# A change to a kernel

A Trainium2 kernel in raw Bass. Each change is traced through the code before it is run; then its result is given, and at the end why.

## The inputs

From the reference program:

~~~python
D_MODEL = 1024
BATCH = 1
SEQ = 256
DEPTH = 2
N_A_LAYERS = DEPTH // 2
N_B_LAYERS = DEPTH - N_A_LAYERS
RMS_EPS = 1e-6
RET_HEADS = D_MODEL // 256
RET_QK_DIM = D_MODEL // RET_HEADS
RET_V_DIM = 2 * D_MODEL // RET_HEADS
RET_IN_WIDTH = 6 * D_MODEL
RET_CHUNK = 128
RET_ROT_BASE = 10000.0
GN_EPS = 1e-6
ATT_HEADS = 16
ATT_HEAD_DIM = D_MODEL // ATT_HEADS
DIL_GROUPS = ((128, 1), (512, 4), (2048, 16))
N_GROUPS = 3
ATT_BLOCK = 128
ROPE_THETA = 500000.0
ROPE_DIMS = ATT_HEAD_DIM // 4
Q_WIDTH = N_GROUPS * ATT_HEADS * ATT_HEAD_DIM
D_FF = 2816
CONV_WIDTH = 3
MEM_LEN = 256
EPS = 1e-6
GLA_HEADS = 4
GLA_DV = 96
GLA_DK = 48
GLA_QK = GLA_HEADS * GLA_DK
GLA_WIDTH = GLA_HEADS * GLA_DV
GLA_GATE_RANK = 16
GLA_TAU = 16.0
GLA_CHUNK = 64
CONV_WIDTH_2 = 256
CONV_K = 3
MLA_HEADS = 6
MLA_NOPE = 64
MLA_ROPE = 32
MLA_V = 64
MLA_Q_RANK = 256
MLA_KV_RANK = 256
MLA_WIDTH = MLA_HEADS * MLA_V
ROPE_BASE = 10000.0
Q_BLOCK = 128
D_MIX = GLA_WIDTH + CONV_WIDTH_2 + MLA_WIDTH
def setup_inputs(seed=0):
    out = dict(first_inputs(seed))
    for name, value in second_inputs(seed + 1).items():
        if name != "x":
            out[name + "_2"] = value
    return out
def setup_inputs(seed=0):
    import zlib
    import numpy as np
    out = dict(_drawn_inputs(seed))
    spreads = {}
    factors = {'kv_norm': 3.264,
     'norm_ffn_post': 2.89,
     'ffn_conv_b': 2.833,
     'norm_mix_2': 4.492,
     'gla_b_gate_2': 44.078,
     'gla_norm_2': 64.0,
     'mla_q_norm_2': 8.0,
     'mla_kv_norm_2': 8.0,
     'norm_xattn_2': 29.041,
     'norm_mem_2': 27.652,
     'norm_final_2': 7.945}
    for name, (base, spread) in spreads.items():
        noise = np.random.default_rng([zlib.crc32(name.encode()), seed]).standard_normal(out[name].shape)
        drawn = base * np.exp(spread * noise) if base else spread * noise
        out[name] = __import__('jax').numpy.asarray(drawn.astype(out[name].dtype))
    for name, factor in factors.items():
        out[name] = (out[name] * factor).astype(out[name].dtype)
    return out
~~~

## The kernel

This version passes the check below. Parts that the changes do not touch are left out, as marked.

~~~python
from contextlib import ExitStack
import numpy as np
import concourse.bass as bass
from concourse import mybir
ALU = mybir.AluOpType
ACT = mybir.ActivationFunctionType
F32 = mybir.dt.float32
F32R = mybir.dt.float32r
I32 = mybir.dt.int32
AX_X = mybir.AxisListType.X
P = 128
SEQ = 256
NT = SEQ // P
D = 1024
KD = D // P
DEPTH = 2
RET_HEADS, RET_QK, RET_V = 4, 256, 512
# ... lines 18 to 22 left out
ORDER = (0, 2, 1)
assert all(d == 1 or d % NT == 0 for w, d in GROUPS)
DIL_KEYS = tuple(SEQ if d == 1 else P for w, d in GROUPS)
# ... lines 26 to 42 left out
EPS = 1e-6
# ... lines 44 to 54 left out
def weight_blocks():
    r = np.arange
    blocks = []
    for h in range(RET_HEADS):
        blocks.append(("block", "ret_w_in", 0, np.concatenate([r(RET_QK) + h * RET_QK, r(RET_QK) + D + h * RET_QK]), r(KD)))
        blocks.append(("block", "ret_w_in", 0, r(RET_V) + 2 * D + h * RET_V, r(KD)))
        blocks.append(("block", "ret_w_in", 0, r(RET_V) + 4 * D + h * RET_V, r(KD)))
    blocks.append(("out", "ret_w_out", 0, r(D), r(RET_KT)))
    def ffn(layer):
        for i in range(FF_TILES):
            cols = np.concatenate([r(P) + i * P + half * D_FF for half in range(2)])
            blocks.append(("block", "ffn_w_up", layer, cols, r(KD)))
            if i % 2 and i > 1:
                blocks.append(("out", "ffn_w_down", layer, r(D), r(2) + i - 3))
        blocks.append(("out", "ffn_w_down", layer, r(D), r(2) + 2 * (UPS - 1)))
# ... lines 70 to 76 left out
    blocks.append(("out", "att_w_o", 0, r(D), r(KD)))
# ... lines 78 to 81 left out
    for l in range(DEPTH):
# ... lines 83 to 91 left out
        blocks.append(("out", "w_out_2", l, r(D), np.array(MIX_TILES)))
# ... lines 93 to 95 left out
        blocks.append(("out", "mem_wo_2", l, r(D), r(MEM_H)))
    return blocks
def chunk_plan():
    chunks, starts, at = [], [], 0
# ... lines 100 to 144 left out
    after = (same & (tok[:, None] > tok[None, :])).astype(f)
# ... lines 146 to 148 left out
def hybrid_stack(nc, x_in, wstream, cols_d, rows_in, gate_in, mem_in, pos_in, ident_d, ret_in, dil_in, sec_in, out):
# ... lines 150 to 153 left out
    with ctx:
# ... lines 155 to 161 left out
        x = sb("x", [P, NT, D])
        xn = sb("xn", [P, NT, D])
# ... lines 164 to 169 left out
        gain_row = sb("gain_row", [P, D])
# ... lines 171 to 178 left out
        sq_sum, rstd, var_eps, half = stat[:, 0:8], stat[:, 8:16], stat[:, 16:24], stat[:, 24:32]
# ... lines 180 to 187 left out
        x_var, ffn_eps = stat[:, 88:90], stat[:, 90:92]
        warm, warm_v = stat[:, 76:77], stat[:, 77:78]
        mem_sq, mem_rstd = stat[:, 72:74], stat[:, 74:76]
        pair = ctx.enter_context(nc.psum_tensor("pair", [P, 2, 2, 512], F32))
        bank = ctx.enter_context(nc.psum_tensor("bank", [P, 4, 512], F32))
# ... lines 193 to 249 left out
        upto, after = tables[:, 384:512], tables[:, 512:640]
# ... lines 251 to 253 left out
        memx = [cut(7000, NT, D), cut(9400, NT, D)]
# ... lines 255 to 264 left out
        half_summed = sem("half_summed")
# ... lines 266 to 271 left out
        hi_ready, lo_ready, chunk_used = sem("hi_ready"), sem("lo_ready"), sem("chunk_used")
# ... lines 273 to 275 left out
        ssq_ready, var_ready, rstd_ready = sem("ssq_ready"), sem("var_ready"), sem("rstd_ready")
# ... lines 277 to 279 left out
        rstd_step = sem("rstd_step")
        x_ready, post_ready = sem("x_ready"), sem("post_ready")
# ... lines 282 to 287 left out
        ffn_eps_ready = sem("ffn_eps_ready")
# ... lines 289 to 303 left out
        class Walk:
            def __init__(self):
                self.chunk = self.block = 0
                self.n = {}
                self.by = [{"a": 0, "v": 0}, {"a": 0, "v": 0}]
            def up(self, what, k=1):
                self.n[what] = self.n.get(what, 0) + k
                return self.n[what]
            def at(self, what):
                return self.n.get(what, 0)
# ... lines 314 to 325 left out
        post_scratch = cut(10000, NT, D)
# ... lines 327 to 332 left out
        def _(sp):
# ... lines 334 to 337 left out
            for c, cuts in enumerate(FIRST_PARTS):
# ... lines 339 to 364 left out
        def _(pool):
# ... lines 366 to 368 left out
            pool.memset(half, -0.5).then_inc(pool_init, 1)
# ... lines 370 to 372 left out
            def inverse_root(out, n, signal, key):
                pool.wait_ge(rstd_step, w.up("step"))
                pool.tensor_tensor(out, var_eps[:, 0:n], half[:, 0:n], ALU.pow).then_inc(signal, 1)
                pool.wait_ge(signal, w.up(key))
            def rsqrt(done, count, sums, out, scale, signal=rstd_ready, key="rstd", eps=EPS):
                n = sums.shape[1]
                pool.wait_ge(done, count)
                pool.tensor_scalar(var_eps[:, 0:n], sums, scale, eps, ALU.mult, ALU.add).then_inc(rstd_step, 1)
                inverse_root(out, n, signal, key)
            def x_rsqrt():
                for t in range(NT):
                    rsqrt(x_ssq, w.up("x_ssq"), x_sq[:, t:t + 1], x_rstd[:, t:t + 1], 1.0 / D, x_rstd_ready, "x_rstd")
            def ffn_rsqrt():
                for t in range(NT):
                    pool.wait_ge(x_ssq, w.up("x_ssq"))
                    pool.tensor_scalar(x_var[:, t:t + 1], x_sq[:, t:t + 1], 1.0 / D, EPS, ALU.mult, ALU.add).then_inc(rstd_step, 1)
                    pool.wait_ge(rstd_step, w.up("step"))
                    pool.tensor_tensor(x_rstd[:, t:t + 1], x_var[:, t:t + 1], half[:, 0:1], ALU.pow).then_inc(x_rstd_ready, 1)
                    w.up("x_rstd")
                pool.tensor_scalar(ffn_eps[:, 0:1], x_var[:, 0:1], EPS, None, ALU.mult).then_inc(ffn_eps_ready, 1)
                pool.tensor_scalar(ffn_eps[:, 1:2], x_var[:, 1:2], D * EPS, None, ALU.mult).then_inc(ffn_eps_ready, 1)
                pool.wait_ge(ffn_eps_ready, w.up("ffn_eps", NT))
            def post_rsqrt(eps=(EPS, D * EPS)):
                rsqrt(ssq_ready, w.up("ssq"), sq_sum[:, 0:1], rstd[:, 0:1], 1.0 / D, eps=eps[0])
                pool.wait_ge(ssq_ready, w.up("ssq", 2))
                pool.tensor_scalar(var_eps[:, 0:1], sq_sum[:, 1:2], sq_sum[:, 2:3], eps[1], ALU.add, ALU.add).then_inc(rstd_step, 1)
                inverse_root(rstd[:, 1:2], 1, rstd_ready, "rstd")
            raw_eps = (ffn_eps[:, 0:1], ffn_eps[:, 1:2])
            def scale_gates(l, first, last):
                for i in range(first, last):
                    pool.wait_ge(gv_ready, l * (FF_TILES - 1) + i)
                    pool.tensor_tensor(f_gate[i % 2], f_u[i % 2][:, 0, :], rstd_row[:, :], ALU.mult).then_inc(gate_scaled, 1)
            def load_gain(row):
                pool.dma_start(gain_row[:, :], rows_in[row].partition_broadcast(P)).then_inc(gain_in, 16)
            x_rsqrt()
            load_gain(0)
            for _ in range(RET_HEADS):
                rsqrt(var_ready, w.up("var"), sq_sum[:, 0:NT], rstd[:, 0:NT], 1.0)
            post_rsqrt()
            pool.wait_ge(x_ready, w.up("x", NT))
            load_gain(1)
            ffn_rsqrt()
            pool.wait_ge(masked, 2 * RET_HEADS)
            pool.dma_start(tables[:, 0:NT * DIL_W + 2 * DIL_ROPE], dil_in).then_inc(tables_in, 16)
            scale_gates(0, 1, FF_TILES - 1)
            post_rsqrt(raw_eps)
# ... lines 419 to 421 left out
            post_rsqrt()
# ... lines 423 to 429 left out
            rsqrt(mem_ssq, NT, mem_sq, mem_rstd, 1.0 / D, mem_rstd_ready, "mem_rstd")
# ... lines 431 to 438 left out
            post_rsqrt(raw_eps)
            for l in range(DEPTH):
                x_rsqrt()
                rsqrt(ssq_ready, w.up("ssq", 2 * NT), sq_sum[:, 0:2 * NT], rstd[:, 0:2 * NT], 1.0 / RANK)
                rsqrt(var_ready, w.up("var"), sq_sum[:, 0:NT * GLA_H], rstd[:, 0:NT * GLA_H], 1.0 / GLA_DV)
# ... lines 444 to 447 left out
                for f in range(2):
                    pool.tensor_scalar(c_o[:, f, :], c_u[:, f, :], cols[:, cw + f * 3 + 2:cw + f * 3 + 3], None, ALU.mult).then_inc(conv_pool, 1)
                    for i, sh in ((1, 1), (0, 2)):
# ... lines 451 to 454 left out
                        pool.tensor_tensor(c_o[:, f, sh:SEQ], c_o[:, f, sh:SEQ], c_tap[:, 0:SEQ - sh], ALU.add).then_inc(conv_pool, 1)
# ... lines 456 to 470 left out
        def _(pe):
            w = Walk()
            def product(out_ap, lhi, llo, rhi, rlo, first, last):
                pe.matmul(out_ap, lhi, rhi, start=first, stop=False, skip_group_check=True)
                pe.matmul(out_ap, lhi, rlo, start=False, stop=False, skip_group_check=True)
                return pe.matmul(out_ap, llo, rhi, start=False, stop=last, skip_group_check=True)
# ... lines 477 to 487 left out
            def tokens(reader, hi, lo, k0=0, lhs_ready=None, between=(), tile=in_order):
                p = begin_block(reader)
                name, layer, cs, ks = chunks[w.chunk]
# ... lines 491 to 494 left out
                while k < left:
                    c = w.chunk
                    pe.wait_ge(lo_ready, c + 1)
                    slot = c % RING
                    for s in range(len(ks)):
# ... lines 500 to 506 left out
                        if s == len(ks) - 1:
                            mm.then_inc(chunk_used, 1)
                        if s % 2 and between:
                            between.pop(0)()
                    w.chunk += 1
            def features(reader, hi, lo, k0=0, lhs_ready=None, between=()):
                p = begin_block(reader)
                between = list(between)
                for k in range(0, KD, 4):
                    c = w.chunk
# ... lines 517 to 519 left out
                    for s in range(4):
# ... lines 521 to 530 left out
                        if s == 3:
                            mm.then_inc(chunk_used, 1)
                        if s % 2 and between:
                            between.pop(0)()
                    w.chunk += 1
            def up_tile(lhs_ready=None, between=(), merged=True):
                p = begin_block("v")
                between = list(between)
                c = w.chunk
                pe.wait_ge(lo_ready, c + 1)
                slot = c % RING
                for k in range(KD):
# ... lines 543 to 548 left out
                            mm = product(pair[:, p, f, 0:SEQ], whi[:, slot, sl], wlo[:, slot, sl], ahi[:, k, :], alo[:, k, :], k == 0, k == KD - 1)
                            continue
                        pe.matmul(pair[:, p, f, :], whi[:, slot, sl], both, start=k == 0, stop=k == KD - 1, skip_group_check=True)
                        mm = pe.matmul(pair[:, p, f, SEQ:2 * SEQ], wlo[:, slot, sl], ahi[:, k, :], start=False, stop=k == KD - 1, skip_group_check=True)
                    if k == KD - 1:
                        mm.then_inc(chunk_used, 1)
                    if k % 2 and between:
                        between.pop(0)()
                w.chunk += 1
            def to_model(hi, lo, tiles, first, last, into=None, between=(), tile_ready=None):
                between = list(between)
                c = w.chunk
                pe.wait_ge(lo_ready, c + 1)
                slot = c % RING
                if into is None:
                    into = [bank[:, 2 * t:2 * t + 2, :] for t in range(NT)]
                todo = [(s, nb, t) for s in range(len(tiles)) for nb in range(2) for t in range(NT)]
                if last:
                    todo.sort(key=lambda i: (i[2], i[2] * i[1]))
                for i, (s, nb, t) in enumerate(todo):
                    if tile_ready is not None and nb == 0 and t == 0:
                        tile_ready(s)
                    k = tiles[s]
                    sl = slice(s * D + nb * 512, s * D + (nb + 1) * 512)
                    tk = slice(t * P, (t + 1) * P)
                    mm = product(into[t][:, nb, :], hi[:, k, tk], lo[:, k, tk], whi[:, slot, sl],
                                 wlo[:, slot, sl], first and s == 0, last and s == len(tiles) - 1)
                    if last and i in (len(todo) // 2 - 1, 3 * len(todo) // 4 - 1):
                        mm.then_inc(half_summed, 1)
                    if i == len(todo) - 1:
                        mm.then_inc(chunk_used, 1)
                    if (i + 1) % 4 == 0 and between:
                        between.pop(0)()
                w.chunk += 1
            sums_read = []
            def summed_in_pairs():
                into, sums_read[:] = [], []
                for t in range(NT):
                    p = begin_block("v")
                    into.append(pair[:, p, :, :])
                    sums_read.append((drained_v[p], w.by[p]["v"]))
                return into
            def nothing():
                pass
            def turn(src, ks, dst):
                for i, k in enumerate(ks):
# ... lines 595 to 601 left out
            def added(t, k):
# ... lines 603 to 621 left out
            def turn_rows(x_there, filler=(0, 0, 0), dst=None):
                base = w.at("turn")
                for t in range(NT):
                    for k in range(KD):
                        if k == 0 and filler[t]:
                            keep_warm(bank[:, 0, t * P:(t + 1) * P] if dst is None else dst, filler[t])
                        x_there(t, k)
                        mm = pe.transpose(bank[:, k // 2, (k % 2 * NT + t) * P:(k % 2 * NT + t + 1) * P],
                                          x[:, t, k * P:(k + 1) * P], ident[:, :])
                        if t == NT - 1 and k % 2:
                            mm.then_inc(turned, 1)
                w.up("turn", KD // 2)
                if filler[2]:
                    keep_warm(next_pair(), filler[2])
                return lambda a, b: pe.wait_ge(turned_lo, base + (b + 1) // 2)
            def mem_turn(l, half):
                p = begin_block("v")
                if half == 0:
                    pe.wait_ge(mem_normed, NT * (l + 1))
                for g in range(2):
                    for i in range(2):
                        k = 4 * half + 2 * g + i
# ... lines 644 to 667 left out
            ready = turn_rows(loaded)
# ... lines 669 to 694 left out
            for h in range(RET_HEADS):
                features("v", ahi, alo, lhs_ready=ready, between=() if h else [nothing, nothing, nothing, spread_rows])
                if h:
                    ret_scores(h - 1)
                tokens("a", ahi, alo)
                p = (w.block - 1) % 2
                r_vpair[h] = (p, w.by[p]["a"])
                if h:
                    ret_mix(h - 1)
                tokens("a", ahi, alo)
                if h:
                    ret_turn(h - 1)
            into = summed_in_pairs()
            base = w.at("turn") - 2 * (RET_HEADS - 1)
            last = RET_HEADS - 1
            follow = {0: lambda: ret_scores(last), 1: lambda: ret_mix(last), 3: lambda: ret_turn(last)}
            for i in range(RET_KT // 2):
                pe.wait_ge(turned_lo, base + i + 1)
                to_model(bhi, blo, (2 * i, 2 * i + 1), i == 0, i == RET_KT // 2 - 1, into)
                follow.get(i, nothing)()
            def ffn(l):
                ready = turn_rows(added, ((14, 5, 7) if l else (15, 6, 7)))
                base = w.at("gv")
                for j in range(UPS + 1):
                    if j < UPS:
                        up_tile(ready if j == 0 else None)
                        up_tile(between=() if j else [spread_rows], merged=j < UPS - 1)
                    if l and j == MEM_AT:
                        mem_turn(0, 0)
                    if j:
                        i = j - 1
                        to_model(bhi, blo, (2 * (i % 4), 2 * (i % 4) + 1), i == 0, i == UPS - 1,
                                 tile_ready=lambda s: pe.wait_ge(gv_lo, base + 2 * i + s + 1))
                    if l and j == MEM_AT:
                        mem_turn(0, 1)
                w.up("gv", FF_TILES)
            ffn(0)
            def dil_turn(b):
                pe.wait_ge(roped, 4 * (b + 1))
# ... lines 734 to 772 left out
            def dil_mix(b, h, filler=0):
# ... lines 774 to 781 left out
                for qt in range(NT):
                    todo = [(g, kt) for g in ORDER for kt in (range(NT) if DIL_KEYS[g] == SEQ else (qt,))]
                    for a, (g, kt) in enumerate(todo):
                        i = h * NG + g
                        at = qt * DIL_W + a * P
                        mm = pe.matmul(bank[:, 3, qt * ATT_HD:(qt + 1) * ATT_HD], pt[:, at:at + P],
                                       v[:, kt, i * ATT_HD:(i + 1) * ATT_HD], start=a == 0, stop=a == len(todo) - 1)
                mm.then_inc(mixed, 1)
            def dil_oturn(b, filler=0):
                keep_warm(bank[:, 2, 0:P], filler)
                pe.wait_ge(head_done, 2 * (b + 1))
                if b:
                    pe.wait_ge(o_split, b)
                for t in range(NT):
                    mm = pe.transpose(bank[:, 3, (2 + t) * P:(3 + t) * P], d_o[:, t, b * P:(b + 1) * P], ident[:, :])
                mm.then_inc(o_turned, 1)
            aside = next_pair()
            keep_warm(aside, 14)
            pe.wait_ge(post_ready, 1 + 3)
            ready = turn_rows(added, (6, 0, 10), aside)
            d_vpair = {}
            for b in range(PAIRS):
                at = {i: nothing for i in range(12)}
                if b == 0:
                    at[3] = spread_phases
                if b:
                    c = b - 1
                    at[2] = lambda c=c: dil_turn(c)
                    at[4] = lambda c=c: dil_scores(c, 0)
                    at[7] = lambda c=c: dil_pturn(c, 0)
                    at[9] = lambda c=c: (dil_mix(c, 0), dil_scores(c, 1))
                if b >= 2:
                    at[0] = lambda c=b - 2: dil_pturn(c, 1)
                    at[2] = lambda c=b - 2: (dil_mix(c, 1), dil_turn(c + 1))
                    at[5] = lambda c=b - 2: dil_oturn(c)
                steps = [at[i] for i in range(12)]
                tokens("a", bhi, blo, lhs_ready=ready if b == 0 else None, between=steps[0:4], tile=by_phase)
                tokens("a", bhi, blo, between=steps[4:8], tile=by_phase)
# ... lines 820 to 824 left out
            c = PAIRS - 1
            dil_pturn(c - 1, 1)
            into = summed_in_pairs()
            steps = [lambda: (dil_mix(c - 1, 1), dil_turn(c)), lambda: dil_scores(c, 0), lambda: dil_oturn(c - 1), lambda: dil_pturn(c, 0),
                     lambda: (dil_mix(c, 0, 8), dil_scores(c, 1)),
                     lambda: (dil_pturn(c, 1, 6), dil_mix(c, 1, 8), dil_oturn(c, 6), keep_warm(bank[:, 2, 0:P], 9))]
            for i in range(KD // 2):
                pe.wait_ge(o_split, 2 * (i + 1))
                to_model(bhi, blo, (KD + 2 * i, KD + 2 * i + 1), i == 0, i == KD // 2 - 1, into, steps[2 * i:2 * i + 2])
            ffn(1)
            def drained(reader):
                p = (w.block - 1) % 2
                return ({"a": drained_a, "v": drained_v}[reader][p], w.by[p][reader])
            for l in range(DEPTH):
                ready = []
                def turn_first():
                    if l == 0:
                        pe.wait_ge(post_ready, 2 * (1 + 3))
                    else:
                        pe.wait_ge(mem_lo, 4 * l)
                    ready.append(turn_rows(summed if l else added))
                rows_there = None if l == 0 else lambda a, b: pe.wait_ge(mem_lo, 4 * (l - 1) + b // 2)
                features("a", bhi, blo, k0=KD, lhs_ready=rows_there, between=[nothing, nothing, turn_first])
                ready = ready[0]
                tokens("v", ahi, alo, lhs_ready=ready, between=[spread_rows])
                pe.wait_ge(spread_out, w.at("spread"))
                cn_done = drained("v")
                tokens("a", ahi, alo)
                gqk_done = drained("a")
                pe.wait_ge(*cn_done)
                turn(m_cn, (0, 1), bank[:, 0, :])
                turn(m_cn, (2, 3), bank[:, 1, :])
                cn_turned = w.up("turn", 2)
                ga, gd = 7 * l, 14 * l
                def gla_rank():
# ... lines 860 to 869 left out
                def gla_sums():
# ... lines 871 to 874 left out
                    for h in range(GLA_H):
                        for i, c in enumerate((1, 2)):
# ... lines 877 to 880 left out
                def gla_turn():
                    pe.wait_ge(gla_act, ga + 5)
                    pe.wait_ge(gla_dve, gd + 5)
                    for s, src in enumerate((g_E1, g_E2)):
# ... lines 885 to 923 left out
                def mla_turn(h):
                    if h == 0:
                        pe.wait_ge(roped, 4 * PAIRS + 4 * (l + 1))
                    for s, src in enumerate((m_q, m_k)):
# ... lines 928 to 977 left out
                for i, k in enumerate(range(0, KD, 2)):
# ... lines 979 to 983 left out
                ready = []
                tokens("a", bhi, blo, k0=KD, between=[nothing, lambda: ready.append(turn_rows(summed))])
                w.up("x_rstd", NT)
                ready = ready[0]
# ... lines 988 to 1016 left out
                for half in range(2):
                    for i in range(2):
                        c = w.chunk + i
                        pe.wait_ge(lo_ready, c + 1)
                        for s in range(4):
                            k = 4 * i + s
                            if half == 0 and s % 2 == 0:
                                ready(k, k + 2)
                            for f in range(2):
                                sl = slice(s * 512 + (2 * half + f) * P, s * 512 + (2 * half + f + 1) * P)
                                mm = product(pair[:, p_q, half, f * SEQ:(f + 1) * SEQ], whi[:, c % RING, sl], wlo[:, c % RING, sl],
                                             ahi[:, k, :], alo[:, k, :], k == 0 and f == 0, k == KD - 1)
                        if half == 1:
                            mm.then_inc(chunk_used, 1)
                        elif i == 1:
                            mm.then_inc(q_half, 1)
                        if half == 1 and i == 0:
# ... lines 1034 to 1036 left out
                w.chunk += 2
# ... lines 1038 to 1069 left out
            assert w.chunk == NCH
        @block.scalar
        def _(act):
# ... lines 1073 to 1076 left out
            def first_hi(c, i):
# ... lines 1078 to 1081 left out
                if b == CW:
                    act.wait_ge(part_hi, part_count(c, a))
                    act.activation(warm, half[:, 0:1], ACT.Copy).then_inc(hi_ready, 1)
            def split_hi(c):
                while split[0] <= min(c + RING, NCH - 1):
                    n = split[0]
                    act.wait_ge(w_landed[n % RAW], 16 * (n // RAW + 1))
                    if n >= RING:
                        act.wait_ge(chunk_used, n - RING + 1)
                    act.activation(whi[:, n % RING, 0:width[n]], raw[:, n % RAW, 0:width[n]], ACT.Copy).then_inc(hi_ready, 1)
                    split[0] += 1
            def used(k):
                for _ in range(k):
                    split_hi(w.chunk)
                    w.chunk += 1
                act.wait_ge(chunk_used, w.chunk)
            def passed():
                w.chunk += 1
                act.wait_ge(chunk_used, w.chunk)
            def catch_up():
                split_hi(w.chunk - 1)
            def row_square(t, wait):
                wait(t)
                act.activation(xn[:, t, :], x[:, t, :], ACT.Square, accum_out=x_sq[:, t:t + 1]).then_inc(x_ssq, 1)
            def row_squares(wait):
                for t in range(NT):
                    row_square(t, wait)
            def added(t):
                act.wait_ge(x_ready, w.up("x"))
            def post_squares(in_pairs=False):
                first, last = (pair[:, w.next_block("v")[0], :, :] if in_pairs else bank[:, 2 * t:2 * t + 2, :] for t in range(NT))
                scratch = post_scratch[:, :, :].rearrange("p t (n c) -> p t n c", n=2)
                act.wait_ge(half_summed, w.up("half"))
                act.activation(scratch[:, 0, :, :], first, ACT.Square, accum_out=sq_sum[:, 0:1]).then_inc(ssq_ready, 1)
                act.wait_ge(half_summed, w.up("half"))
                act.activation(scratch[:, 1, 0, :], last[:, 0, :], ACT.Square, accum_out=sq_sum[:, 1:2]).then_inc(ssq_ready, 1)
                w.chunk += 1
                act.wait_ge(chunk_used, w.chunk)
                act.activation(scratch[:, 1, 1, :], last[:, 1, :], ACT.Square, accum_out=sq_sum[:, 2:3]).then_inc(ssq_ready, 1)
            def turn_out(dst, tiles, gain, src=None):
                g = w.up("turn") - 1
                act.wait_ge(turned, g + 1)
                for i, k in enumerate(tiles):
                    for hi, gcol in zip(dst, gain):
                        mm = act.activation(hi[0][:, hi[1] + k, :], src[:, i * SEQ:(i + 1) * SEQ], ACT.Copy,
                                            scale=1.0 if gcol is None else cols[:, gcol + k:gcol + k + 1])
                mm.then_inc(turned_hi, 1)
            def rows_out(dst, gain):
                for g in range(KD // 2):
                    turn_out(dst, (2 * g, 2 * g + 1), gain, bank[:, g, :])
            def read_block(dst, cs=None, func=ACT.Copy, scale=None):
                p, n, _ = w.next_block("a")
                wd = 512 if cs is None else cs
                if scale is None:
                    ins = act.activation(dst, pair[:, p, :, 0:wd], func)
                else:
# ... lines 1138 to 1140 left out
            def spread_row(squared=False):
                act.wait_ge(rstd_spread, w.up("spread"))
                if squared:
                    act.activation(rstd_sq, bank[:, 0, 0:SEQ], ACT.Square).then_inc(act_step, 1)
# ... lines 1145 to 1192 left out
            post_squares(in_pairs=True)
            def mem_out(l, half):
                p, n, _ = w.next_block("v")
                for g in range(2):
                    act.wait_ge(mem_turned, w.up("mem"))
                    for i in range(2):
                        k = 4 * half + 2 * g + i
# ... lines 1200 to 1209 left out
            def ffn(l):
                split_hi(w.chunk - 2)
                row_square(0, added)
                rows_out([(ahi, 0)], [COLS["norm_ffn_pre"] + l * KD])
                row_square(1, added)
# ... lines 1215 to 1218 left out
                for i in range(FF_TILES):
# ... lines 1220 to 1240 left out
                    if l and i == 3:
                        act.wait_ge(mem_in_sem, 16)
                        for t in range(NT):
                            act.activation(post_scratch[:, t, :], memx[0][:, t, :], ACT.Square, accum_out=mem_sq[:, t:t + 1]).then_inc(mem_ssq, 1)
# ... lines 1245 to 1269 left out
            row_squares(added)
# ... lines 1271 to 1274 left out
            def dil_exp(b, h):
                n = 2 * b + h
                act.wait_ge(max_ready, n + 1)
                for qt, sl in enumerate((slice(0, DIL_W), slice(DIL_W, 2 * DIL_W))):
                    act.activation(d_p[n % 2][:, sl], d_p[n % 2][:, sl], ACT.Exp, bias=nmx[:, qt:qt + 1],
                                   scale=ATT_HD ** -0.5, accum_out=den[:, qt:qt + 1]).then_inc(exp_done, 1)
# ... lines 1281 to 1322 left out
            post_squares(in_pairs=True)
# ... lines 1324 to 1326 left out
            def summed(t):
                if t == 1:
                    w.chunk += 1
                p, n, _ = w.next_block("v")
                act.wait_ge(drained_v[p], n)
            for l in range(DEPTH):
                row_squares(added if l == 0 else summed)
# ... lines 1334 to 1347 left out
                for s in range(2):
                    for t in range(NT):
                        i = s * NT + t
                        sl = slice(s * RANK, (s + 1) * RANK)
                        act.activation(m_cn[:, t, sl], pair[:, p, t, sl], ACT.Square, scale=x_rstd[:, t:t + 1], accum_out=sq_sum[:, i:i + 1]).then_inc(ssq_ready, 1)
# ... lines 1353 to 1416 left out
                def mla(g):
# ... lines 1418 to 1424 left out
                    if 0 <= g - 1 < MLA_H:
                        h = g - 1
                        act.wait_ge(max_ready, mla_at(l) + h + 1)
                        for qt, sl in enumerate((slice(0, P), slice(P, 384))):
                            act.activation(m_p[h % 2][:, sl], m_p[h % 2][:, sl], ACT.Exp, bias=nmx[:, qt:qt + 1],
                                           scale=MQK ** -0.5, accum_out=den[:, qt:qt + 1]).then_inc(exp_done, 1)
                def mix_out(g):
                    tiles, gains = mix_tiles[g]
                    act.wait_ge(turned, w.up("turn"))
                    for i in range(2):
                        ins = act.activation(bhi[:, tiles[i], :], bank[:, g, i * SEQ:(i + 1) * SEQ], ACT.Copy,
                                             scale=1.0 if gains[i] is None else cols[:, gains[i]:gains[i] + 1])
# ... lines 1437 to 1464 left out
                split_hi(w.chunk)
# ... lines 1466 to 1476 left out
                def mem_exp(h):
# ... lines 1478 to 1481 left out
                    for t in range(NT):
                        act.activation(e_p[h % 2][:, t, :], bank[:, h % 2, t * MEM_LEN:(t + 1) * MEM_LEN], ACT.Exp,
                                       bias=nmx[:, t:t + 1], scale=q_scale[:, t:t + 1], accum_out=den[:, t:t + 1]).then_inc(exp_done, 1)
# ... lines 1485 to 1496 left out
                split_hi(w.chunk - 2)
# ... lines 1498 to 1522 left out
        def _(dve):
# ... lines 1524 to 1532 left out
            def used(k):
                for _ in range(k):
                    split_lo(w.chunk)
                    w.chunk += 1
                dve.wait_ge(chunk_used, w.chunk)
            def passed():
                w.chunk += 1
                dve.wait_ge(chunk_used, w.chunk)
            def catch_up():
                split_lo(w.chunk - 1)
            def step(ins):
                ins.then_inc(dve_step, 1)
                dve.wait_ge(dve_step, w.up("step"))
            def low_half(lo, src, hi, gcol):
                if gcol is None:
                    return dve.tensor_tensor(lo, src, hi.bitcast(F32), ALU.subtract)
                return dve.scalar_tensor_tensor(lo, src, cols[:, gcol:gcol + 1], hi.bitcast(F32), ALU.mult, ALU.subtract)
            def turn_out(dst, tiles, gain, src):
                dve.wait_ge(turned_hi, w.up("turn"))
                for i, k in enumerate(tiles):
                    for (hi, lo, k0), gcol in zip(dst, gain):
                        ins = low_half(lo[:, k0 + k, :], src[:, i * SEQ:(i + 1) * SEQ], hi[:, k0 + k, :],
                                       None if gcol is None else gcol + k)
                ins.then_inc(turned_lo, 1)
            def rows_out(dst, gain):
                for g in range(KD // 2):
# ... lines 1559 to 1565 stand in the diff
                for t in range(NT):
                    if in_pairs:
                        p, n, _ = w.next_block("v")
                        sums.append(pair[:, p, :, :])
                        done.append((drained_v[p], n))
                    else:
                        sums.append(bank[:, 2 * t:2 * t + 2, :])
                base = w.up("post", 1 if in_pairs else 3) - (1 if in_pairs else 3)
                if not in_pairs:
# ... lines 1575 to 1588 stand in the diff
                dve.scalar_tensor_tensor(x[:, 1, 0:D // 2], xn[:, 1, 0:D // 2], rstd[:, 1:2], x[:, 1, 0:D // 2], ALU.mult, ALU.add).then_inc(x_half, 1)
                dve.wait_ge(*done[1])
                dve.scalar_tensor_tensor(x[:, 1, D // 2:D], xn[:, 1, D // 2:D], rstd[:, 1:2], x[:, 1, D // 2:D], ALU.mult, ALU.add).then_inc(x_ready, 1)
            def add_product():
                xh = x[:, :, :].rearrange("p t (n c) -> p t n c", n=2)
                p, n, _ = w.next_block("v")
                dve.wait_ge(half_summed, w.up("half"))
                dve.tensor_tensor(xh[:, 0, :, :], xh[:, 0, :, :], pair[:, p, :, :], ALU.add).then_inc(drained_v[p], 1)
                p, n, _ = w.next_block("v")
                dve.wait_ge(half_summed, w.up("half"))
                dve.tensor_tensor(xh[:, 1, 0, :], xh[:, 1, 0, :], pair[:, p, 0, :], ALU.add).then_inc(x_half, 1)
                w.chunk += 1
                dve.wait_ge(chunk_used, w.chunk)
                dve.tensor_tensor(xh[:, 1, 1, :], xh[:, 1, 1, :], pair[:, p, 1, :], ALU.add).then_inc(drained_v[p], 1)
            def mem_scale(l):
                for t in range(NT):
                    dve.tensor_scalar(memx[l][:, t, :], memx[l][:, t, :], mem_rstd[:, t:t + 1], None, ALU.mult).then_inc(mem_normed, 1)
            def mem_out(l, half):
                p, n, _ = w.next_block("v")
                for g in range(2):
                    dve.wait_ge(mem_hi, w.up("mem"))
                    for i in range(2):
                        k = 4 * half + 2 * g + i
                        ins = low_half(blo[:, KD + k, :], pair[:, p, g, i * SEQ:(i + 1) * SEQ], bhi[:, KD + k, :], COLS["norm_mem_2"] + l * KD + k)
# ... lines 1613 to 1619 left out
            def first_lo(c, i):
# ... lines 1621 to 1624 left out
                if b == CW:
                    dve.wait_ge(part_lo, n)
                    dve.tensor_copy(warm_v, half[:, 0:1]).then_inc(lo_ready, 1)
# ... lines 1628 to 1639 left out
            def rotate(h):
# ... lines 1641 to 1651 left out
                dve.tensor_tensor(o[:, :, SEQ:512], r_c[:, :, SEQ:512], r_s[:, :, 0:SEQ], ALU.add).then_inc(rotated, 1)
# ... lines 1653 to 1658 left out
            def ret_norm(h, g_at):
# ... lines 1660 to 1666 left out
                dve.tensor_copy(sq_sum[:, 0:NT], mv[:, :, 1]).then_inc(var_ready, 1)
                dve.wait_ge(rstd_ready, w.up("rstd"))
                if h:
                    dve.wait_ge(turned, w.at("turn"))
                for t in range(NT):
                    dve.tensor_scalar(r_z[:, t, :], bank[:, 1 + t, :], mv[:, t, 0:1], rstd[:, t:t + 1], ALU.subtract, ALU.mult).then_inc(dve_step, 1)
# ... lines 1673 to 1708 left out
            add_post(in_pairs=True)
            def rope_angles():
# ... lines 1711 to 1718 left out
                c2 = float(np.float32(np.float32((2 * np.pi - c1) * 2 ** 21).round() / 2 ** 21))
                c3 = float(np.float32(2 * np.pi - c1 - c2))
                step(dve.tensor_scalar(turns, ang, float(1 / (2 * np.pi)), magic, ALU.mult, ALU.add))
                step(dve.tensor_scalar(turns, turns, magic, None, ALU.subtract))
                for part in (c1, c2, c3):
                    step(dve.scalar_tensor_tensor(ang, turns, -part, ang, ALU.mult, ALU.add))
# ... lines 1725 to 1727 left out
                dve.tensor_scalar(tmp16, tmp16, -1.0, float(np.pi / 2), ALU.mult, ALU.add).then_inc(rope_ready, 1)
            def ffn(l):
# ... lines 1730 to 1735 left out
                for i in range(FF_TILES):
# ... lines 1737 to 1741 left out
                    if i < FF_TILES - 1:
                        dve.wait_ge(cross_out, w.up("cross"))
                        dve.tensor_tensor(f_u[i % 2], pair[:, p, :, 0:SEQ], f_cross[i % 2], ALU.add).then_inc(drained_v[p], 1)
# ... lines 1745 to 1749 left out
                    if 0 < i < FF_TILES - 1:
                        dve.wait_ge(conv_base, w.up("base"))
                    else:
# ... lines 1753 to 1756 left out
                        step(dve.tensor_scalar(cv, gate, cols[:, at + 2:at + 3], cols[:, at + 3:at + 4], ALU.mult, ALU.add))
                    step(dve.scalar_tensor_tensor(cv[:, 1:SEQ], gate[:, 0:SEQ - 1], cols[:, at + 1:at + 2], cv[:, 1:SEQ], ALU.mult, ALU.add))
                    dve.scalar_tensor_tensor(cv[:, 2:SEQ], gate[:, 0:SEQ - 2], cols[:, at:at + 1], cv[:, 2:SEQ], ALU.mult, ALU.add).then_inc(conv_done, 1)
# ... lines 1760 to 1785 left out
            def rope(buf, p, n):
# ... lines 1787 to 1793 left out
                dve.tensor_tensor(v[:, :, h:2 * h], d_rc[:, :, h:2 * h], d_rs[:, :, 0:h], ALU.add).then_inc(roped, 1)
            flat = bank[:, 0:3, :].rearrange("p a b -> p (a b)")
            def softmax_max(src, mask, dst, parts, scale, n, prior):
# ... lines 1797 to 1801 left out
                for more, qt, s, m in parts:
                    if more and qt == 0:
                        dve.wait_ge(dve_step, w.at("step"))
                    dve.tensor_tensor_reduce(dst[:, m], src[:, s], mask[:, m], 1.0, mx[:, qt:qt + 1] if more else -3.0e38,
                                             ALU.add, ALU.max, mx[:, qt:qt + 1]).then_inc(dve_step, 1)
# ... lines 1807 to 1880 left out
            add_post(in_pairs=True)
            ffn(1)
            for l in range(DEPTH):
# ... lines 1884 to 1894 left out
                w.up("ssq", 2 * NT)
                dve.wait_ge(rstd_ready, w.up("rstd"))
                for s in range(2):
                    for t in range(NT):
                        i = s * NT + t
                        sl = slice(s * RANK, (s + 1) * RANK)
                        ins = dve.tensor_scalar(m_cn[:, t, sl], pair[:, p, t, sl], rstd[:, i:i + 1], x_rstd[:, t:t + 1], ALU.mult, ALU.mult)
# ... lines 1902 to 1917 left out
                dve.scalar_tensor_tensor(g_e.rearrange("p t d -> p (t d)"), g_la.rearrange("p t d -> p (t d)"), -2.0,
                                         bank[:, 3, 0:2 * GQK], ALU.mult, ALU.add).then_inc(gla_dve, 1)
# ... lines 1920 to 1947 left out
                for t in range(NT):
# ... lines 1949 to 1955 left out
                    dve.tensor_tensor(qr[:, :, h2:], qc[:, :, h2:], qs[:, :, 0:h2], ALU.add).then_inc(roped, 1)
# ... lines 1957 to 1971 left out
                for c, bk in ((1, 3), (2, 0)):
                    for h in range(GLA_H):
                        hs = slice(h * GLA_DV, (h + 1) * GLA_DV)
                        ins = dve.scalar_tensor_tensor(g_st[K, c, hs], g_st[K, c - 1, hs], dec[:, (c - 1) * GLA_H + h:(c - 1) * GLA_H + h + 1],
                                                       bank[K, bk, hs], ALU.mult, ALU.add)
# ... lines 1977 to 1989 left out
                dve.tensor_tensor(m_kr[:, :, h2:], kc[:, :, h2:], ks[:, :, 0:h2], ALU.add).then_inc(dve_step, 1)
# ... lines 1991 to 1997 left out
                def gla_norm():
# ... lines 1999 to 2001 left out
                    for t in range(NT):
                        ins = dve.tensor_reduce(sq_sum[:, t * GLA_H:(t + 1) * GLA_H], g_sq[:, t, :].rearrange("p (h d) -> p h d", h=GLA_H), AX_X, ALU.add)
                        ins.then_inc(gla_dve if t == 0 else var_ready, 1)
                def gla_gate():
                    go = ocat[:, :, 0:GV]
                    dve.wait_ge(rstd_ready, w.up("rstd"))
                    for t in range(NT):
                        got = go[:, t, :].rearrange("p (h d) -> p h d", h=GLA_H)
                        dve.tensor_tensor(got, got, rstd[:, t * GLA_H:(t + 1) * GLA_H].unsqueeze(2).to_broadcast([P, GLA_H, GLA_DV]), ALU.mult).then_inc(gla_dve, 1)
# ... lines 2011 to 2032 left out
                def mix_out(g):
                    tiles, gains = mix_tiles[g]
                    dve.wait_ge(turned_hi, w.up("turn"))
                    for i in range(2):
                        ins = low_half(blo[:, tiles[i], :], bank[:, g, i * SEQ:(i + 1) * SEQ], bhi[:, tiles[i], :], gains[i])
# ... lines 2038 to 2071 left out
                split_lo(w.chunk - 2)
# ... lines 2073 to 2110 left out
                split_lo(w.chunk - 2)
# ... lines 2112 to 2132 left out
def kernel(**inputs):
# ... lines 2134 to 2138 left out
    for (name, layer, cs, ks), at in zip(chunks, starts):
# ... lines 2140 to 2150 left out
    post, ffp = a["norm_mix_post"], a["norm_ffn_post"]
    rows = np.stack([post[0], ffp[0], post[1], ffp[1], a["norm_final_2"]])
# ... lines 2153 to 2159 left out
    args.append(nc.dram_tensor("out_d", (SEQ, D), F32, kind="ExternalOutput").ap())
# ... lines 2161 to 2163 left out
~~~

## The check

Each version is built for the chip and then run in the instruction-level simulator with its race detector on. The run must end, and the outputs must be finite and agree with the reference within bounds. A version can fail by a data race, a semaphore race, a deadlock, NaN or inf, wrong values, a read of memory that it has not written, or a refusal by the build. The simulator fills memory that was never written with NaN and refuses most reads of bytes that still belong to an earlier tile. The race detector takes semaphore waits and drains, with what follows from them, as order. Queue order serves between TensorE's matmuls and transposes, except in the row-tile case below; on another engine it does not order a compute instruction's write after an earlier compute instruction's read, whatever the distance. It also counts as data races, when nothing orders them, two engines on one PSUM bank and 32-partition quadrant, reads included; two matmuls from different row tiles of one tiling mode into one bank and quadrant; and two Pool instructions in which different Q7 cores both read or both write the same 16 partitions, the cores being counted from each operand's start partition. A wait on an engine's compute instruction covers its earlier compute instructions. Most reads of SBUF or PSUM bytes last written under another tensor's name are refused, padding included.

## Change 1, to the kernel above

~~~diff
--- before.py
+++ after.py
@@ -1559,7 +1559,6 @@
                     turn_out(dst, (2 * g, 2 * g + 1), gain, bank[:, g, :])
             def add_post(in_pairs=False):
                 w.chunk += 1
-                w.up("half", 2)
                 gains = gain_row[:, :].rearrange("p (n c) -> p n c", n=2)
                 xg = xn[:, :, :].rearrange("p t (n c) -> p t n c", n=2)
                 sums, done = [], []
@@ -1575,14 +1574,15 @@
                     done = [(post_ready, base + 1), (post_ready, base + 3)]
                 half_done = base + (1 if in_pairs else 2)
                 dve.wait_ge(gain_in, 16 * w.up("gain"))
-                dve.wait_ge(ssq_ready, w.up("ssq"))
+                w.up("ssq", 3)
+                dve.wait_ge(half_summed, w.up("half"))
                 dve.tensor_tensor(xg[:, 0, :, :], sums[0], gains, ALU.mult).then_inc(done[0][0], 1)
-                dve.wait_ge(ssq_ready, w.up("ssq"))
+                dve.wait_ge(half_summed, w.up("half"))
                 dve.scalar_tensor_tensor(xg[:, 1, 0, :], sums[1][:, 0, :], float(D) ** 0.5, gains[:, 0, :], ALU.mult, ALU.mult).then_inc(post_ready, 1)
                 dve.wait_ge(*done[0])
                 dve.wait_ge(rstd_ready, w.up("rstd"))
                 dve.scalar_tensor_tensor(x[:, 0, :], xn[:, 0, :], rstd[:, 0:1], x[:, 0, :], ALU.mult, ALU.add).then_inc(x_ready, 1)
-                dve.wait_ge(ssq_ready, w.up("ssq"))
+                dve.wait_ge(chunk_used, w.chunk)
                 dve.scalar_tensor_tensor(xg[:, 1, 1, :], sums[1][:, 1, :], float(D) ** 0.5, gains[:, 1, :], ALU.mult, ALU.mult).then_inc(done[1][0], 1)
                 dve.wait_ge(post_ready, half_done)
                 dve.wait_ge(rstd_ready, w.up("rstd"))
~~~

### Trace

1. The diff, in order.
 - Hunk 1 removes `w.up("half", 2)` at the head of DVE's `add_post`. This is the build-time counter for `half_summed`.
 - Hunk 2a replaces the first `ssq_ready` wait by `w.up("ssq", 3)`, which is bookkeeping only, and a wait on `half_summed`. The guarded read is `sums[0]`.
 - Hunk 2b replaces the second `ssq_ready` wait by the next `half_summed` count. The guarded read is `sums[1][:, 0, :]`.
 - Hunk 2c replaces the third `ssq_ready` wait by `dve.wait_ge(chunk_used, w.chunk)`. The guarded read is `sums[1][:, 1, :]`.
 - No shape, buffer or increment changes. The banks involved are those of `pair` or of `bank`.

2. Counters. Before, one call advanced "half" by 2 and "ssq" by 1+1+1. After, "half" advances by 1+1 and "ssq" by 3. The totals per call are equal, so later DVE waits such as the one in `add_product`, or `w.up("ssq", 2 * NT)` before the rstd wait, see the same bases. On the first call the two half waits ask for 1 and 2. PE increments `half_summed` at `i in (len(todo) // 2 - 1, 3 * len(todo) // 4 - 1)`; with two tiles `todo` has 8 entries, so these fall at i = 3 and i = 5. The counts match.

3. Is the data complete at each new wait? With `last`, the sort key `(i[2], i[2] * i[1])` puts all t=0 work first, then t=1 nb=0, then t=1 nb=1. Count 1 covers t=0 in both halves, count 2 covers t=1 nb=0, and `chunk_used` after i = 7 covers t=1 nb=1. `w.chunk += 1` stands at the head of `add_post`, so the third wait names the block's last chunk, as ACT's own `w.chunk += 1` then `wait_ge(chunk_used, w.chunk)` does. Against TensorE's writes the new waits are sufficient, and no hang arises from them.

4. Who else reads those banks? ACT, in `post_squares`: `first, last = (pair[:, w.next_block("v")[0], :, :] if in_pairs else bank[:, 2 * t:2 * t + 2, :] ...)`. It waits `half_summed` for the same count, then runs `act.activation(scratch[:, 0, :, :], first, ACT.Square, ...)` with `.then_inc(ssq_ready, 1)`. DVE's `sums` are built from the same expressions, `pair[:, p, :, :]` or `bank[:, 2 * t:2 * t + 2, :]`. Both engines therefore read the same two banks on all 128 partitions.

5. What orders ACT's read against DVE's? Previously `dve.wait_ge(ssq_ready, ...)` did: that increment rides on the ACT Square itself, so DVE began only after ACT had finished. In the new text, the instructions before DVE's `tensor_tensor(xg[:, 0, :, :], sums[0], gains, ALU.mult)` are waits on `gain_in` and on `half_summed` only. Neither depends on the Square. In the other direction, `post_squares` waits only `half_summed` and `chunk_used`, so ACT does not wait for DVE either.

6. First trip in numbers. In the last chunk of the retention output projection, PE raises `half_summed` to 1. ACT starts Square over t=0's two banks, 1024 columns. DVE, with the gain row landed, starts its multiply over those two banks at the same count. The Trainium skill's PSUM page states that ScalarE-read with VectorE-read on one bank and quadrant collides, whichever bytes are touched, and colliding reads return wrong data. The check counts reads of two engines on one bank and quadrant as a data race.

7. Could `rstd_ready` rescue the later pairs? For t=1 nb=0, DVE waits only for half count 2, ahead of any rstd wait, so it meets ACT's second Square unordered. Before the t=1 nb=1 read stands `dve.wait_ge(rstd_ready, w.up("rstd"))`, but that count comes from `rsqrt(ssq_ready, w.up("ssq"), sq_sum[:, 0:1], ...)`, which needs only the first Square. ACT's third Square, `last[:, 1, :]` after `chunk_used`, remains unordered with DVE. All three pairs are exposed.

8. SBUF side: Pool's `post_rsqrt` still waits `ssq_ready` for `sq_sum`, and DVE reads `rstd` only after `rstd_ready`. The squares go to `post_scratch`, not to `xn`. The x updates still wait on `post_ready`. Nothing else printed is loosened by the removed waits.

9. Weighing: values may be arithmetically right and no wait is unreachable, but ACT and DVE read identical PSUM banks with no ordering in the first `add_post`, and again in each later one. The forecast is a PSUM bank conflict reported by the race detector at that first call.

Verdict before the run: it fails with a data race (chance of passing: 3 in 100).

### Result

The version failed with a data race.

~~~text
PsumBankConflict: PSUM bank conflict (core 0): Activation READ(pair) and the earlier DVE READ(pair) both use PSUM bank 0, partitions 0-31, and nothing orders them: the earlier instruction is DVE instruction #128 and engine Activation is only synchronized with DVE instructions through #126.
Prior Instruction I-10880 : DVE TensorTensor wait:S[half_summed]>=1 out=[dt.float32@xn_set:[[2048, 128], [1, 1024]]] in=[dt.float32@pair_set:[[2048, 128], [1, 1024]], dt.float32@gain_row_set:[[1024, 128], [1, 1024]]] op=AluOpType.mult  update:S[drained_by_dve0]++1
Current Instruction I-8990 : ACT Activation wait:S[half_summed]>=1 out=[dt.float32@arena_set+10000:[[13344, 128], [1, 1024]], dt.float32@stat_set:[[96, 128], [1, 1]]] in=[dt.float32@pair_set:[[2048, 128], [1, 1024]], 0, 1, 0] func=ActivationFunctionType.Square  update:S[ssq_ready]++1
~~~

## Trying a fix

Steps 5 and 6 found this fault. The message pairs DVE #128, the `xg[:, 0]` multiply, with ACT's first Square: both wait `half_summed>=1` and read `pair` bank 0, and ACT knows DVE only through #126. The first two Squares should follow DVE's reads; `ssq_ready` before the third keeps PE's reuse covered.

~~~diff
--- before.py
+++ after.py
@@ -1110,9 +1110,22 @@
                 act.wait_ge(x_ready, w.up("x"))
             def post_squares(in_pairs=False):
-                first, last = (pair[:, w.next_block("v")[0], :, :] if in_pairs else bank[:, 2 * t:2 * t + 2, :] for t in range(NT))
+                base = w.at("post_read")
+                w.up("post_read", 1 if in_pairs else 3)
+                sums, done = [], []
+                for t in range(NT):
+                    if in_pairs:
+                        p, n, _ = w.next_block("v")
+                        sums.append(pair[:, p, :, :])
+                        done.append((drained_v[p], n))
+                    else:
+                        sums.append(bank[:, 2 * t:2 * t + 2, :])
+                        done.append((post_ready, base + 1))
+                first, last = sums
                 scratch = post_scratch[:, :, :].rearrange("p t (n c) -> p t n c", n=2)
                 act.wait_ge(half_summed, w.up("half"))
+                act.wait_ge(*done[0])
                 act.activation(scratch[:, 0, :, :], first, ACT.Square, accum_out=sq_sum[:, 0:1]).then_inc(ssq_ready, 1)
                 act.wait_ge(half_summed, w.up("half"))
+                act.wait_ge(post_ready, base + (1 if in_pairs else 2))
                 act.activation(scratch[:, 1, 0, :], last[:, 0, :], ACT.Square, accum_out=sq_sum[:, 1:2]).then_inc(ssq_ready, 1)
                 w.chunk += 1
@@ -1583,5 +1596,5 @@
                 dve.wait_ge(rstd_ready, w.up("rstd"))
                 dve.scalar_tensor_tensor(x[:, 0, :], xn[:, 0, :], rstd[:, 0:1], x[:, 0, :], ALU.mult, ALU.add).then_inc(x_ready, 1)
-                dve.wait_ge(chunk_used, w.chunk)
+                dve.wait_ge(ssq_ready, w.at("ssq"))
                 dve.scalar_tensor_tensor(xg[:, 1, 1, :], sums[1][:, 1, :], float(D) ** 0.5, gains[:, 1, :], ALU.mult, ALU.mult).then_inc(done[1][0], 1)
                 dve.wait_ge(post_ready, half_done)
~~~

Each shared read is now ordered, the first two DVE before ACT, the third ACT before DVE. DVE's third multiply follows all three Squares, so `post_ready` 4 and 8 still release `bank` to PE; `x_ready` likely covers the first pair. DVE needs only the first Square for its `rstd` wait, so these lines form no cycle. The risk is a left-out DVE step before `add_post` that needs ACT work after `post_squares`, or a block count that differs on ACT. Chance of passing: 77 in 100.

The patched version passed the check.

The pass confirms the patch as a whole; it was not run on a chip, and no hunk was tested alone. The patch cures the fault: all three pairs of reads are ordered, and two of DVE's reads keep the producer's count. It gives up the third read's new wait, and ACT's first two Squares now wait for DVE and, through it, for the gain row. In the `in_pairs` calls the `drained_v` increment of t=0 now comes before ACT's first Square, so it no longer tells TensorE that this Square is done; that `x_ready` keeps TensorE off those banks until then stayed a guess at left-out lines.

## Why change 1 failed

The check and the Trainium skill's PSUM page give the rule: two engines on one bank and 32-partition quadrant conflict when nothing orders them, reads included. Before the change the three `ssq_ready` waits protected these lines, since each counted an increment carried by ACT's own Square.

A chip would be harmed too (not run): the PSUM page reports that ScalarE and VectorE reads overlapping on one bank raise `PSUM_COLLISION` and mostly return wrong data.

The trace in hindsight. Step 5 decided it, and step 6 named the very pair in the message. Steps 4 to 7 hold. Step 8 is false in its last sentence: the increments on DVE's reads, `drained_v` or `post_ready`, used to imply that ACT's Squares were done, and no longer did. TensorE counts `post_ready` in `pe.wait_ge(post_ready, 1 + 3)` before `turn_rows` writes `bank` again, so that order against ACT's reads was loosened too; the patched version restores it with the `ssq_ready` wait before DVE's third read. Step 8 is also inexact on the x updates: with `in_pairs`, the update of t=0 and that of the second half of t=1 wait on `drained_v`, through `done[0]` and `done[1]`. The failing run settles the first pair only; the later pairs of step 7 follow from the code. Step 7's third pair holds, since the second rstd count, which needs all three Squares, is awaited only after that DVE read.

To carry over. When a consumer's wait is moved from another reader's semaphore to the producer's, check whether the old wait also kept the two engines' reads of one PSUM bank apart, and whether later writers relied on it to know that both readers were done.
